# A change to a kernel

A Trainium2 kernel in Tile for eight cores. Each change is traced through the code before it is run; then its result is given, and at the end why.

## The inputs

From the reference program:

~~~python
D_MODEL = 1024
BATCH = 1
SEQ = 512
DEPTH = 2
D_MIX = D_MODEL
D_A = D_MIX // 2
D_B = D_MIX - D_A
G_A = 8
DG_A = D_A // G_A
H_B = 8
DH_B = D_B // H_B
CHUNK = 128
Q_BLOCK = 128
PROJ_COLS = 2 * D_A + 3 * D_B
PEER_HEADS = 8
PEER_DK = 128
PEER_HALF = PEER_DK // 2
N_KEYS = 128
N_EXPERTS = N_KEYS * N_KEYS
PEER_TOPK = 16
PEER_TOK_BLOCK = 128
EPS = 1e-6
kernel_name = "hybrid_gmlp_stickbreak_peer_adaln"
_drawn_inputs = setup_float32
def setup_float32(seed: int = 0) -> dict:
    key = jax.random.key(0)
    ks = jax.random.split(key, 20)
    f = jnp.float32
    L = DEPTH
    x = jax.random.normal(ks[0], (BATCH, SEQ, D_MODEL), f)
    c = jax.random.normal(ks[1], (BATCH, D_MODEL), f)
    ada_w = jax.random.normal(ks[2], (L, D_MODEL, 6 * D_MODEL), f) * (0.5 * D_MODEL ** -0.5)
    ada_b = jax.random.normal(ks[3], (L, 6 * D_MODEL), f) * 0.02
    norm1_g = 1.0 + 0.02 * jax.random.normal(ks[4], (L, D_MODEL), f)
    norm2_g = 1.0 + 0.02 * jax.random.normal(ks[5], (L, D_MODEL), f)
    w_in = jax.random.normal(ks[6], (L, D_MODEL, PROJ_COLS), f) * D_MODEL ** -0.5
    sgu_w = jax.random.normal(ks[7], (L, G_A, CHUNK, CHUNK), f) * CHUNK ** -0.5
    sgu_b = 1.0 + 0.02 * jax.random.normal(ks[8], (L, G_A, CHUNK), f)
    out_norm_a = 1.0 + 0.02 * jax.random.normal(ks[9], (L, D_A), f)
    out_norm_b = 1.0 + 0.02 * jax.random.normal(ks[10], (L, D_B), f)
    w_out = jax.random.normal(ks[11], (L, D_MIX, D_MODEL), f) * D_MIX ** -0.5
    peer_wq = jax.random.normal(ks[12], (L, D_MODEL, PEER_HEADS * PEER_DK), f) * D_MODEL ** -0.5
    peer_k1 = jax.random.normal(ks[13], (L, N_KEYS, PEER_HALF), f) * PEER_HALF ** -0.5
    peer_k2 = jax.random.normal(ks[14], (L, N_KEYS, PEER_HALF), f) * PEER_HALF ** -0.5
    peer_u = jax.random.normal(ks[15], (L, N_EXPERTS, D_MODEL), f) * D_MODEL ** -0.5
    peer_v = jax.random.normal(ks[16], (L, N_EXPERTS, D_MODEL), f) * PEER_HEADS ** -0.5
    final_g = 1.0 + 0.02 * jax.random.normal(ks[17], (D_MODEL,), f)
    return {"x": x, "c": c, "ada_w": ada_w, "ada_b": ada_b, "norm1_g": norm1_g,
            "norm2_g": norm2_g, "w_in": w_in, "sgu_w": sgu_w, "sgu_b": sgu_b,
            "out_norm_a": out_norm_a, "out_norm_b": out_norm_b, "w_out": w_out,
            "peer_wq": peer_wq, "peer_k1": peer_k1, "peer_k2": peer_k2,
            "peer_u": peer_u, "peer_v": peer_v, "final_g": final_g}
def setup_float32(seed=0):
    import zlib
    import numpy as np
    out = dict(_drawn_inputs(seed))
    spreads = {}
    factors = {'norm1_g': 4.634,
     'norm2_g': 4.761,
     'sgu_b': 8.0,
     'out_norm_a': 6.804,
     'out_norm_b': 6.781,
     'final_g': 2.866}
    for name, (base, spread) in spreads.items():
        noise = np.random.default_rng([zlib.crc32(name.encode()), seed]).standard_normal(out[name].shape)
        drawn = base * np.exp(spread * noise) if base else spread * noise
        out[name] = __import__('jax').numpy.asarray(drawn.astype(out[name].dtype))
    for name, factor in factors.items():
        out[name] = (out[name] * factor).astype(out[name].dtype)
    return out
def setup_inputs():
    return {k: jnp.asarray(v).astype(jnp.bfloat16) for k, v in setup_float32(0).items()}
~~~

## The kernel

This version passes the check below.

~~~python
from concourse import bass, mybir
from concourse.kernels.custom_comms import mesh
F32 = mybir.dt.float32
BF = mybir.dt.bfloat16
HF = mybir.dt.float16
U32 = mybir.dt.uint32
AF = mybir.ActivationFunctionType
ALU = mybir.AluOpType
AX = mybir.AxisListType
CORES = ("core_a", "core_b", "hbm")
GROUPS = [list(range(8))]
EPS = 1e-6
NEG = -3.0e38
RECTS = ((0, 1, 16), (1, 1, 8), (2, 2, 5), (4, 4, 3), (8, 8, 1))
NC = sum(a * b for _, a, b in RECTS)
def input_shard_spec():
    return {
        "c": (None, CORES),
        "ada_w": (None, CORES, None),
        "sgu_w": (None, CORES, None, None),
        "sgu_b": (None, CORES, None),
        "out_norm_a": (None, CORES),
        "out_norm_b": (None, CORES),
        "peer_u": (None, CORES, None),
        "peer_v": (None, CORES, None),
    }
def kernel(tc, ins, outs):
    from contextlib import ExitStack
    with ExitStack() as es:
        _Kernel(tc, ins, outs, es).run()
class _Kernel:
    def __init__(self, tc, ins, outs, es):
        self.tc, self.nc, self.out = tc, tc.nc, outs[0]
        self.i = {k: v for k, v in ins.items()}
        self.sb = es.enter_context(tc.sbuf_pool(name="sb", bufs=1))
        self.ps = es.enter_context(tc.psum_pool(name="ps", bufs=1))
    def t(self, shape, dt, tag, bufs=1):
        return self.sb.tile(shape, dt, name=tag, tag=tag, bufs=bufs)
    def p(self, tag, dt=F32, shape=(128, 512)):
        n = {"m": 3, "u": 2, "v": 2, "g": 1}[tag]
        return self.ps.tile(list(shape), dt, name="ps_" + tag, tag=tag, bufs=n)
    def consts(self):
        nc = self.nc
        g = nc.gpsimd
        def sel(ap, pattern, base, cm, op, fill):
            g.affine_select(out=ap, in_=ap, pattern=pattern, base=base, channel_multiplier=cm, compare_op=op, fill=fill)
        self.ident = self.t([128, 128], BF, "ident")
        nc.vector.memset(self.ident[:], 1.0)
        sel(self.ident[:], [[-1, 128]], 0, 1, ALU.is_equal, 0.0)
        self.ones = self.t([128, 128], BF, "ones")
        nc.vector.memset(self.ones[:], 1.0)
        self.onesn = self.t([128, 128], BF, "onesn")
        nc.vector.memset(self.onesn[:], -1.0)
        self.trin = self.t([128, 128], BF, "trin")
        nc.vector.memset(self.trin[:], -1.0)
        sel(self.trin[:], [[-1, 128]], 0, 1, ALU.is_gt, 0.0)
        self.iota2 = self.t([128, 128, 2], BF, "iota2")
        g.iota(self.iota2[:], pattern=[[1, 128], [0, 2]], base=0, channel_multiplier=0, allow_small_or_imprecise_dtypes=True)
        self.iotac = self.t([128, NC], F32, "iotac")
        g.iota(self.iotac[:], pattern=[[1, NC]], base=0, channel_multiplier=0, allow_small_or_imprecise_dtypes=True)
        self.maskh = self.t([128, 4], BF, "maskh")
        nc.vector.memset(self.maskh[:], 1.0)
        sel(self.maskh[:], [[-32, 4]], 0, 1, ALU.is_ge, 0.0)
        sel(self.maskh[:], [[32, 4]], 31, -1, ALU.is_ge, 0.0)
        self.r32 = self.t([128, 32], BF, "r32")
        nc.vector.memset(self.r32[:], 0.0)
        for h in range(4):
            sel(self.r32[:], [[-1, 32]], -32 * h, 1, ALU.not_equal, 1.0)
        self.eps = self.t([128, 1], F32, "eps")
        nc.vector.memset(self.eps[:], EPS)
    def load_params(self):
        nc, i = self.nc, self.i
        p1 = self.t([45, 128], BF, "p1")
        d = nc.sync.dma_start
        d(out=p1[44:45, :], in_=i["c"][:, :])
        d(out=p1[0:16, :], in_=i["norm1_g"][:, :].rearrange("l (k p) -> (l k) p", p=128))
        d(out=p1[16:32, :], in_=i["norm2_g"][:, :].rearrange("l (k p) -> (l k) p", p=128))
        d(out=p1[32:40, :], in_=i["final_g"][:].rearrange("(k p) -> k p", p=128))
        d(out=p1[40:42, 0:64], in_=i["out_norm_a"][:, :])
        d(out=p1[40:42, 64:128], in_=i["out_norm_b"][:, :])
        d(out=p1[42:44, :], in_=i["sgu_b"][:, 0, :])
        p2 = self.t([96, 128], BF, "p2")
        d(out=p2[:], in_=i["ada_b"][:, :].rearrange("l (k p) -> (l k) p", p=128))
        ps = self.p("m", BF, (128, 1024))
        nc.tensor.transpose(ps[:, 0:45], p1[:], self.ident[0:45, 0:45])
        nc.tensor.transpose(ps[:, 64:160], p2[:], self.ident[0:96, 0:96])
        self.par = self.t([128, 45], F32, "par")
        self.adab = self.t([128, 96], F32, "adab")
        nc.vector.tensor_copy(self.par[:], ps[:, 0:45])
        nc.vector.tensor_copy(self.adab[:], ps[:, 64:160])
        c = self.par[:, 44:45]
        e = self.t([128, 1], F32, "ce")
        nc.scalar.activation(e[:], c, AF.Exp, scale=-1.0)
        nc.vector.tensor_scalar(e[:], e[:], 1.0, None, ALU.add)
        nc.vector.reciprocal(e[:], e[:])
        self.cact = self.t([128, 1], HF, "cact")
        nc.vector.tensor_tensor(self.cact[:], e[:], c, ALU.mult)
    def load_x(self):
        nc = self.nc
        pid = nc.sync.partition_id()
        self.xT = []
        for b in range(2):
            xo = self.t([32, 1024], BF, "xo", 1)
            nc.sync.dma_start(out=xo[:], in_=self.i["x"][0, bass.ds(pid * 32 + 256 * b, 32), :])
            ps = self.p("m", BF, (128, 1024))
            for k in range(8):
                nc.tensor.transpose(ps[:, 32 * k:32 * k + 32], xo[:, 128 * k:128 * k + 128], self.ident[0:32, 0:32])
            xT = self.t([128, 8, 32], F32, "xT", 4)
            nc.vector.tensor_copy(xT[:].rearrange("p k t -> p (k t)"), ps[:, 0:256])
            self.xT.append(xT)
    def load_ada(self, l):
        nc = self.nc
        parts = []
        for q in range(4):
            a = self.t([128, 1536], BF, "w4", 4)
            nc.sync.dma_start(out=a[:], in_=self.i["ada_w"][l, :, 1536 * q:1536 * q + 1536])
            parts.append(a)
        return parts
    def mods(self, l, halves):
        nc = self.nc
        ps = self.p("m")
        for n in range(48):
            a = halves[n // 12]
            o = (n % 12) * 128
            nc.tensor.matmul(ps[:, n:n + 1], lhsT=a[:, o:o + 128], rhs=self.cact[:], start=True, stop=True)
        mp = self.t([128, 48], F32, "modp", 2)
        nc.vector.tensor_copy(mp[:], ps[:, 0:48])
        ma = self.t([128, 8, 48], F32, "moda", 1)
        mesh.tile_mesh_allgather_device(self.tc, ma[:], mp[:], "R p f -> S p R f", replica_groups=GROUPS)
        m = self.t([128, 6, 8], F32, f"mod{l}")
        mf = m[:].rearrange("p j k -> p (j k)")
        nc.vector.tensor_reduce(mf, ma[:].rearrange("p r c -> p c r"), AX.X, ALU.add)
        nc.vector.tensor_tensor(mf, mf, self.adab[:, 48 * l:48 * l + 48], ALU.add)
        a1 = self.t([128, 8], F32, f"a1_{l}")
        a2 = self.t([128, 8], F32, f"a2_{l}")
        nc.vector.scalar_tensor_tensor(a1[:], m[:, 1, :], 1.0, self.par[:, 8 * l:8 * l + 8], ALU.add, ALU.mult)
        nc.vector.scalar_tensor_tensor(a2[:], m[:, 4, :], 1.0, self.par[:, 16 + 8 * l:24 + 8 * l], ALU.add, ALU.mult)
        self.mod[l], self.a1[l], self.a2[l] = m, a1, a2
    def load_win(self, l):
        nc = self.nc
        pid = nc.sync.partition_id()
        w = self.t([128, 8, 5, 64], BF, "win", 1)
        src = self.i["w_in"][l, :, :].rearrange("(k p) (f r c) -> p k f (r c)", p=128, f=5, c=64)
        for slot, f in enumerate((0, 1, 4, 2, 3)):
            nc.sync.dma_start(out=w[:, :, slot, :], in_=src[:, :, f, bass.ds(pid * 64, 64)])
        self.win[l] = w
    def load_small(self):
        nc = self.nc
        self.wc, self.kk = [], []
        for l in range(2):
            s = self.t([128, 128], BF, "sguw", 2)
            nc.sync.dma_start(out=s[:], in_=self.i["sgu_w"][l, 0, :, :])
            nc.gpsimd.affine_select(out=s[:], in_=s[:], pattern=[[-1, 128]], base=0, channel_multiplier=1, compare_op=ALU.is_ge, fill=0.0)
            k = self.t([128, 128], BF, "knat", 2)
            nc.sync.dma_start(out=k[:, 0:64], in_=self.i["peer_k1"][l, :, :])
            nc.sync.dma_start(out=k[:, 64:128], in_=self.i["peer_k2"][l, :, :])
            ps = self.p("m", BF, (128, 1024))
            nc.tensor.transpose(ps[:, 0:128], s[:], self.ident[:])
            nc.tensor.transpose(ps[:, 128:256], k[:], self.ident[:])
            w = self.t([128, 128], BF, f"wc{l}")
            kt = self.t([128, 128], BF, f"kk{l}")
            nc.vector.tensor_copy(w[:], ps[:, 0:128])
            nc.vector.tensor_copy(kt[:], ps[:, 128:256])
            self.wc.append(w)
            self.kk.append(kt)
    def load_sq(self, name, l):
        nc = self.nc
        w = self.t([128, 8, 1024], BF, name, 1)
        s = self.i[name][l, :, :]
        for q in range(8):
            if name == "w_out":
                nc.sync.dma_start(out=w[0:64, q, :], in_=s[64 * q:64 * q + 64, :])
                nc.sync.dma_start(out=w[64:128, q, :], in_=s[512 + 64 * q:576 + 64 * q, :])
            else:
                nc.sync.dma_start(out=w[:, q, :], in_=s[128 * q:128 * q + 128, :])
        return w
    def load_u(self, l):
        nc = self.nc
        self.UT[l] = []
        for e in range(16):
            un = self.t([128, 1024], BF, "unat", 2)
            nc.sync.dma_start(out=un[:], in_=self.i["peer_u"][l, 128 * e:128 * e + 128, :])
            ps = self.p("m", BF, (128, 1024))
            for k in range(8):
                nc.tensor.transpose(ps[:, 128 * k:128 * k + 128], un[:, 128 * k:128 * k + 128], self.ident[:])
            ut = self.t([128, 8, 128], BF, "UT", 16)
            if e % 2 == 0:
                nc.vector.tensor_copy(ut[:].rearrange("p k e -> p (k e)"), ps[:])
            else:
                nc.scalar.copy(ut[:].rearrange("p k e -> p (k e)"), ps[:])
            self.UT[l].append(ut)
    def load_v(self, l):
        nc = self.nc
        self.V[l] = []
        for e in range(16):
            v = self.t([128, 1024], BF, "V", 16)
            nc.sync.dma_start(out=v[:], in_=self.i["peer_v"][l, 128 * e:128 * e + 128, :])
            self.V[l].append(v)
    def rstd(self, out, in_, n):
        nc = self.nc
        pp, s = in_.start_partition(), in_.shape[0]
        nc.scalar.activation(out, in_, AF.Ln, bias=self.eps[pp:pp + s, :], scale=1.0 / n)
        nc.scalar.activation(out, out, AF.Exp, scale=-0.5)
    def norm(self, xT, a, sh, out):
        nc = self.nc
        sq = self.t([128, 256], BF, "nsq", 1)
        nc.scalar.square(sq[:], xT[:].rearrange("p k t -> p (k t)"))
        ps = self.p("m")
        for k in range(8):
            nc.tensor.matmul(ps[:, 0:32], lhsT=self.ones[:], rhs=sq[:, 32 * k:32 * k + 32], start=k == 0, stop=k == 7)
        r = self.t([128, 32], F32, "nr", 2)
        self.rstd(r[:], ps[:, 0:32], 1024.0)
        tmp = self.t([128, 8, 32], F32, "ntmp", 2)
        nc.vector.tensor_tensor(tmp[:], xT[:], r[:].unsqueeze(1).to_broadcast([128, 8, 32]), ALU.mult)
        ab = a.unsqueeze(2).to_broadcast([128, 8, 32])
        if sh is None:
            nc.vector.tensor_tensor(out, tmp[:], ab, ALU.mult)
            return
        nc.vector.tensor_tensor(tmp[:], tmp[:], ab, ALU.mult)
        nc.vector.tensor_tensor(out, tmp[:], sh.unsqueeze(2).to_broadcast([128, 8, 32]), ALU.add)
    def gather(self, hT, tag):
        H = self.t([128, 8, 8, 32], HF, "H", 3)
        mesh.tile_mesh_allgather_device(self.tc, H[:], hT[:], "R p k t -> S p k R t", replica_groups=GROUPS)
        return H
    def pre(self, l, b):
        hT = self.t([128, 8, 32], HF, "hT", 2)
        self.norm(self.xT[b], self.a1[l][:], self.mod[l][:, 0, :], hT[:])
        self.H[b] = self.gather(hT, "H")
    def mix(self, l, b):
        nc = self.nc
        H, win = self.H[b], self.win[l]
        if b == 0:
            self.kT = self.t([64, 512], HF, "kT", 2)
            self.vb = []
        ps = self.p("m")
        for k in range(8):
            nc.tensor.matmul(ps[:, 0:256], lhsT=win[:, k, 3:5, :], rhs=H[:, k, :, :], start=k == 0, stop=k == 7)
        qT = self.t([64, 256], HF, "qT", 2)
        nc.scalar.mul(qT[:], ps[0:64, 0:256], 0.125)
        nc.vector.tensor_copy(self.kT[:, 256 * b:256 * b + 256], ps[64:128, 0:256])
        pt = self.p("m")
        for tt in range(2):
            for k in range(8):
                nc.tensor.matmul(pt[:, 192 * tt:192 * tt + 192], lhsT=H[:, k, 4 * tt:4 * tt + 4, :], rhs=win[:, k, 0:3, :],
                                 start=k == 0, stop=k == 7)
        ptv = pt[:, 0:384].rearrange("p (t c) -> p t c", t=2)
        vb = self.t([128, 2, 64], HF, "vb", 4)
        nc.vector.tensor_copy(vb[:], ptv[:, :, 128:192])
        self.vb += [vb[:, 0, :], vb[:, 1, :]]
        uv = self.t([128, 2, 128], F32, "uv", 1)
        nc.scalar.activation(uv[:], ptv[:, :, 0:128], AF.Gelu_apprx_tanh)
        ymix = self.t([128, 256], HF, "ymix", 2)
        ptab, ltab = [], []
        for jp in range(b + 1):
            diag = jp == b
            w = 384 if diag else 512
            zp = self.p("m")
            for j in (0, 1):
                t0 = 128 if diag and j else 0
                nc.tensor.matmul(zp[:, 256 * j:256 * j + 256 - t0], lhsT=self.kT[:, 256 * jp + 128 * j:256 * jp + 128 * j + 128],
                                 rhs=qT[:, t0:256], start=True, stop=True)
            ab = self.t([128, 512], F32, "att_a", 1)
            nc.scalar.activation(ab[:, 0:w], zp[:, 0:w], AF.Abs)
            nc.scalar.activation(ab[:, 0:w], ab[:, 0:w], AF.Exp, scale=-1.0)
            nc.scalar.activation(ab[:, 0:w], ab[:, 0:w], AF.Ln, bias=1.0)
            sp = self.t([128, 512], BF, "att_sp", 2)
            nc.vector.scalar_tensor_tensor(sp[:, 0:w], zp[:, 0:w], 0.0, ab[:, 0:w], ALU.max, ALU.add)
            ls = self.t([128, 512], BF, "att_ls", 2)
            nc.vector.scalar_tensor_tensor(ls[:, 0:w], zp[:, 0:w], 0.0, ab[:, 0:w], ALU.min, ALU.subtract)
            if diag:
                self.causal(sp, 0.0)
                self.causal(ls, -1.0e30)
            ptab.append(sp)
            ltab.append(ls)
        aT = []
        for jp in range(b + 1):
            diag = jp == b
            w = 384 if diag else 512
            pp = self.p("m")
            for j in (0, 1):
                t0 = 128 if diag and j else 0
                o = pp[:, 256 * j:256 * j + 256 - t0]
                terms = [(self.trin, ptab[jp][:, 256 * j:256 * j + 256 - t0], t0)]
                for j2 in range(2 * jp + j + 1, 2 * b + 2):
                    u0 = 128 if j2 == 2 * b + 1 else 0
                    c0 = 256 * (j2 % 2)
                    terms.append((self.onesn, ptab[j2 // 2][:, c0:c0 + 256 - u0], u0))
                nc.tensor.matmul(o, lhsT=self.ident[:], rhs=ltab[jp][:, 256 * j:256 * j + 256 - t0], start=True, stop=False)
                for n, (wt, rh, u0) in enumerate(terms):
                    nc.tensor.matmul(pp[:, 256 * j + u0 - t0:256 * j + 256 - t0], lhsT=wt[:], rhs=rh, start=False,
                                     stop=n == len(terms) - 1)
            a = self.t([128, 512], HF, "att_p", 2)
            nc.scalar.activation(a[:, 0:w], pp[:, 0:w], AF.Exp)
            aT.append(a)
        yp = self.p("m")
        for j in range(2 * b + 2):
            t0 = 128 if j == 2 * b + 1 else 0
            c0 = 256 * (j % 2)
            nc.tensor.matmul(yp[64:128, t0:256], lhsT=self.vb[j], rhs=aT[j // 2][:, c0:c0 + 256 - t0],
                             start=j == 0, stop=j == 2 * b + 1)
        sq = self.t([128, 256], BF, "ysq", 1)
        nc.scalar.square(sq[64:128, :], yp[64:128, 0:256])
        sp2 = self.p("m")
        nc.tensor.matmul(sp2[64:128, 0:256], lhsT=self.ones[64:128, 0:64], rhs=sq[64:128, :], start=True, stop=True)
        ry = self.t([128, 256], F32, "ry", 1)
        self.rstd(ry[64:128, :], sp2[64:128, 0:256], 64.0)
        nc.vector.scalar_tensor_tensor(ymix[64:128, :], yp[64:128, 0:256], self.par[64:128, 40 + l:41 + l], ry[64:128, :],
                                       ALU.mult, ALU.mult)
        st = self.t([128, 2, 6], F32, "bnst", 2)
        mv = self.t([128, 2, 2], F32, "bnmv", 2)
        for tt in range(2):
            nc.vector.bn_stats(st[:, tt, :], uv[:, tt, 64:128])
            nc.vector.bn_aggr(mv[:, tt, :], st[:, tt, :])
        rv = self.t([128, 2], F32, "rv", 2)
        self.rstd(rv[:], mv[:, :, 1], 1.0)
        vn = self.t([128, 2, 64], BF, "vn", 2)
        for tt in range(2):
            nc.vector.tensor_scalar(vn[:, tt, :], uv[:, tt, 64:128], mv[:, tt, 0:1], rv[:, tt:tt + 1], ALU.subtract, ALU.mult)
        sg = self.p("m")
        nc.tensor.matmul(sg[:, 0:128], lhsT=self.wc[l][:], rhs=vn[:].rearrange("p t c -> p (t c)"), start=True, stop=True)
        ya = self.t([128, 2, 64], F32, "ya", 1)
        nc.vector.scalar_tensor_tensor(ya[:], sg[:, 0:128].rearrange("p (t c) -> p t c", t=2), self.par[:, 42 + l:43 + l],
                                       uv[:, :, 0:64], ALU.add, ALU.mult)
        ysq = self.t([128, 2, 64], F32, "yasq", 1)
        nc.vector.tensor_tensor(ysq[:], ya[:], ya[:], ALU.mult)
        ss = self.t([128, 2], F32, "yass", 2)
        nc.vector.tensor_reduce(ss[:], ysq[:], AX.X, ALU.add)
        ra = self.t([128, 2], F32, "ra", 2)
        self.rstd(ra[:], ss[:], 64.0)
        yn = self.t([128, 2, 64], BF, "yn", 2)
        nc.vector.tensor_tensor(yn[:], ya[:], ra[:].unsqueeze(2).to_broadcast([128, 2, 64]), ALU.mult)
        tp = self.p("m", BF, (128, 1024))
        for tt in range(2):
            nc.tensor.transpose(tp[0:64, 128 * tt:128 * tt + 128], yn[:, tt, :], self.ident[:])
        nc.vector.tensor_scalar(ymix[0:64, :], tp[0:64, 0:256], self.par[0:64, 40 + l:41 + l], None, ALU.mult)
        Y = self.t([128, 8, 32], HF, "Y", 2)
        mesh.tile_mesh_alltoall_device(self.tc, Y[:], ymix[:].rearrange("p (r t) -> p r t", r=8), "R p S f -> S p R f",
                                       replica_groups=GROUPS)
        self.Y[b] = Y
    def causal(self, tl, fill):
        for c0 in (0, 256):
            self.nc.gpsimd.affine_select(out=tl[:, c0:c0 + 128], in_=tl[:, c0:c0 + 128], pattern=[[1, 128]], base=0,
                                         channel_multiplier=-1, compare_op=ALU.is_gt, fill=fill)
    def post(self, l, b):
        nc = self.nc
        Y = self.Y[b]
        ps = self.p("m")
        for k in range(8):
            for r in range(8):
                nc.tensor.matmul(ps[:, 32 * k:32 * k + 32], lhsT=self.wout[:, r, 128 * k:128 * k + 128], rhs=Y[:, r, :],
                                 start=r == 0, stop=r == 7)
        self.residual(b, ps, self.mod[l][:, 2, :])
        hT = self.t([128, 8, 32], HF, "h2T", 2)
        self.norm(self.xT[b], self.a2[l][:], self.mod[l][:, 3, :], hT[:])
        self.h2T[b] = hT
        self.H2[b] = self.gather(hT, "H2")
    def residual(self, b, ps, gate):
        nc = self.nc
        tmp = self.t([128, 8, 32], F32, "ntmp", 2)
        nc.vector.tensor_tensor(tmp[:], ps[:, 0:256].rearrange("p (k t) -> p k t", k=8),
                                gate.unsqueeze(2).to_broadcast([128, 8, 32]), ALU.mult)
        x2 = self.t([128, 8, 32], F32, "xT", 4)
        nc.vector.tensor_tensor(x2[:], tmp[:], self.xT[b][:], ALU.add)
        self.xT[b] = x2
    def router(self, l, b):
        nc = self.nc
        v = nc.vector
        hT = self.h2T[b]
        ps = self.p("m")
        for h in range(8):
            for k in range(8):
                nc.tensor.matmul(ps[:, 32 * h:32 * h + 32], lhsT=self.wq[:, k, 128 * h:128 * h + 128], rhs=hT[:, k, :],
                                 start=k == 0, stop=k == 7)
        qT = self.t([128, 256], HF, "rq", 1)
        nc.scalar.copy(qT[:], ps[:, 0:256])
        S = []
        for w in range(2):
            sp = self.p("m")
            for h in range(8):
                hp, g = h % 4, h // 4
                nc.tensor.matmul(sp[32 * hp:32 * hp + 32, 128 * g:128 * g + 128], lhsT=qT[64 * w:64 * w + 64, 32 * h:32 * h + 32],
                                 rhs=self.kk[l][64 * w:64 * w + 64, :], start=True, stop=True, tile_position=(64 * w, 32 * hp))
            s = self.t([128, 2, 128], F32, "rs", 2)
            nc.scalar.copy(s[:].rearrange("p g n -> p (g n)"), sp[:, 0:256])
            S.append(s)
        vals = self.t([128, 2, 2, 16], F32, "rv16", 2)
        idx = self.t([128, 2, 2, 16], U32, "ri16", 2)
        for g in range(2):
            for w in range(2):
                self.top16(vals[:, w, g, :], idx[:, w, g, :], S[w][:, g, :], 128)
        idf = self.t([128, 2, 2, 16], F32, "rif", 2)
        v.tensor_copy(idf[:], idx[:])
        v.tensor_scalar(idf[:, 0], idf[:, 0], 128.0, None, ALU.mult)
        cand = self.t([128, 2, NC], F32, "cand", 1)
        cidx = self.t([128, 2, NC], F32, "cidx", 1)
        off = 0
        for j, n1, n2 in RECTS:
            for dst, src in ((cand, vals), (cidx, idf)):
                v.tensor_tensor(dst[:, :, off:off + n1 * n2].rearrange("p g (a b) -> p g a b", a=n1),
                                src[:, 0, :, j:j + n1].unsqueeze(3).to_broadcast([128, 2, n1, n2]),
                                src[:, 1, :, 0:n2].unsqueeze(2).to_broadcast([128, 2, n1, n2]), ALU.add)
            off += n1 * n2
        top = self.t([128, 2, 16], F32, "ctop", 2)
        pos = self.t([128, 2, 16], U32, "cpos", 2)
        for g in range(2):
            self.top16(top[:, g, :], pos[:, g, :], cand[:, g, :], NC)
        posf = self.t([128, 2, 16], F32, "cposf", 2)
        v.tensor_copy(posf[:], pos[:])
        ci = self.t([128, 2, 16], F32, "ci", 2)
        for g in range(2):
            eq = self.t([128, 16, NC], F32, "w4", 4)
            v.tensor_tensor(eq[:], posf[:, g, :].unsqueeze(2).to_broadcast([128, 16, NC]),
                            self.iotac[:].unsqueeze(1).to_broadcast([128, 16, NC]), ALU.is_equal)
            v.tensor_tensor(eq[:], eq[:], cidx[:, g, :].unsqueeze(1).to_broadcast([128, 16, NC]), ALU.mult)
            v.tensor_reduce(ci[:, g, :], eq[:], AX.X, ALU.add)
        ciu = self.t([128, 2, 16], U32, "ciu", 2)
        v.tensor_copy(ciu[:], ci[:])
        i12 = self.t([128, 2, 2, 16], U32, "i12", 2)
        v.tensor_single_scalar(i12[:, 0], ciu[:], 7, ALU.logical_shift_right)
        v.tensor_single_scalar(i12[:, 1], ciu[:], 127, ALU.bitwise_and)
        qgk = self.t([128, 3, 2, 16], BF, "qgk", 2)
        v.tensor_copy(qgk[:, 1:3], i12[:])
        ex = self.t([128, 2, 16], F32, "ex", 2)
        v.tensor_tensor(ex[:], top[:], top[:, :, 0:1].to_broadcast([128, 2, 16]), ALU.subtract)
        nc.scalar.activation(ex[:], ex[:], AF.Exp)
        es = self.t([128, 2], F32, "es", 2)
        v.tensor_reduce(es[:], ex[:], AX.X, ALU.add)
        v.reciprocal(es[:], es[:])
        v.tensor_tensor(qgk[:, 0], ex[:], es[:].unsqueeze(2).to_broadcast([128, 2, 16]), ALU.mult)
        E = self.t([128, 6, 4, 16], BF, "E", 1)
        v.tensor_tensor(E[:], qgk[:].rearrange("p q g k -> p (q g) k").unsqueeze(2).to_broadcast([128, 6, 4, 16]),
                        self.maskh[:].unsqueeze(1).unsqueeze(3).to_broadcast([128, 6, 4, 16]), ALU.mult)
        tp = self.p("m")
        for q in range(3):
            for g in range(2):
                nc.tensor.matmul(tp[64 * g:64 * g + 64, 32 * q:32 * q + 32], lhsT=E[:, 2 * q + g, :, :], rhs=self.r32[:],
                                 start=True, stop=True, tile_position=(0, 64 * g))
        hk = self.t([128, 3, 32], BF, "hk", 2)
        v.tensor_copy(hk[:].rearrange("p q t -> p (q t)"), tp[:, 0:96])
        sh = [128, 8, 128, 2]
        Gs = self.t([128, 128, 32], BF, "Gs", 1)
        for th in range(2):
            hv = hk[:, :, 16 * th:16 * th + 16].rearrange("p q (a b) -> p q a b", b=2)
            oh = []
            for q in (1, 2):
                o = self.t(sh, BF, "w4", 4)
                v.tensor_tensor(o[:], self.iota2[:].unsqueeze(1).to_broadcast(sh), hv[:, q].unsqueeze(2).to_broadcast(sh),
                                ALU.is_equal)
                oh.append(o)
            v.tensor_tensor(oh[0][:], oh[0][:], hv[:, 0].unsqueeze(2).to_broadcast(sh), ALU.mult)
            for tq in range(4):
                pg = self.p("g")
                for n in range(4):
                    tk = 4 * tq + n
                    nc.tensor.matmul(pg[:, 128 * n:128 * n + 128], lhsT=oh[1][:, tk // 2, :, tk % 2],
                                     rhs=oh[0][:, tk // 2, :, tk % 2], start=True, stop=True)
                t0 = 16 * th + 4 * tq
                dst = Gs[:, :, t0:t0 + 4].rearrange("p i t -> p t i")
                src = pg[:].rearrange("p (t i) -> p t i", t=4)
                if tq % 2:
                    v.tensor_copy(dst, src)
                else:
                    nc.scalar.copy(dst, src)
        Gr = self.t([128, 16, 8, 32], BF, "Gr", 1)
        gs = Gs[:].rearrange("p (r i) t -> p r i t", r=8)
        for q in range(2):
            mesh.tile_mesh_alltoall_device(self.tc, Gr[:, 8 * q:8 * q + 8], gs[:, :, 8 * q:8 * q + 8, :], "R p S i t -> S p i R t",
                                           replica_groups=GROUPS)
        self.Gr[b] = Gr
    def top16(self, vals, idx, src, n):
        v = self.nc.vector
        tmp = self.t([128, 128], F32, "t16", 2)
        v.max(vals[:, 0:8], src)
        v.max_index(idx[:, 0:8], vals[:, 0:8], src)
        v.match_replace(tmp[:, 0:n], vals[:, 0:8], src, NEG)
        v.max(vals[:, 8:16], tmp[:, 0:n])
        v.max_index(idx[:, 8:16], vals[:, 8:16], tmp[:, 0:n])
    def up(self, l, b):
        nc = self.nc
        H2 = self.H2[b]
        A = [self.t([128, 4, 256], BF, "A", 4) for _ in range(4)]
        for ep in range(8):
            ps = self.p("u")
            for s in range(2):
                for k in range(8):
                    nc.tensor.matmul(ps[:, 256 * s:256 * s + 256], lhsT=self.UT[l][2 * ep + s][:, k, :], rhs=H2[:, k, :, :],
                                     start=k == 0, stop=k == 7)
            nc.scalar.activation(A[ep // 2][:, 2 * (ep % 2):2 * (ep % 2) + 2, :].rearrange("p e t -> p (e t)"), ps[:],
                                 AF.Gelu_apprx_tanh)
        self.A[b] = A
    def down(self, l, b):
        nc = self.nc
        A, Gr = self.A[b], self.Gr[b]
        for q in range(4):
            nc.vector.tensor_tensor(A[q][:], A[q][:], Gr[:, 4 * q:4 * q + 4, :, :].rearrange("p i r t -> p i (r t)"), ALU.mult)
        ys = self.t([128, 8, 256], BF, "w4", 4)
        for kp in range(4):
            ps = self.p("v")
            for s in range(2):
                k = 2 * kp + s
                for e in range(16):
                    nc.tensor.matmul(ps[:, 256 * s:256 * s + 256], lhsT=self.V[l][e][:, 128 * k:128 * k + 128],
                                     rhs=A[e // 4][:, e % 4, :], start=e == 0, stop=e == 15)
            dst = ys[:, 2 * kp:2 * kp + 2, :].rearrange("p k t -> p (k t)")
            src = ps[:]
            if kp % 2:
                nc.vector.tensor_copy(dst, src)
            else:
                nc.scalar.copy(dst, src)
        yr = self.t([128, 8, 8, 32], BF, "yr", 1)
        mesh.tile_mesh_alltoall_device(self.tc, yr[:], ys[:].rearrange("p k (r t) -> p k r t", r=8), "R p k S t -> S p R k t",
                                       replica_groups=GROUPS)
        ps = self.p("m")
        for r in range(8):
            nc.tensor.matmul(ps[:, 0:256], lhsT=self.ident[:], rhs=yr[:, r, :, :], start=r == 0, stop=r == 7)
        self.residual(b, ps, self.mod[l][:, 5, :])
    def fin(self, b):
        nc = self.nc
        y = self.t([128, 8, 32], BF, "hT", 2)
        self.norm(self.xT[b], self.par[:, 32:40], None, y[:])
        ps = self.p("m", BF, (128, 1024))
        for k in range(8):
            nc.tensor.transpose(ps[0:32, 128 * k:128 * k + 128], y[:, k, :], self.ident[:])
        yo = self.t([32, 1024], BF, "xo", 1)
        nc.vector.tensor_copy(yo[:], ps[0:32, :])
        ya = self.t([32, 8, 1024], BF, ("peer_wq", "w_out")[b], 1)
        mesh.tile_mesh_allgather_device(self.tc, ya[:], yo[:], "R p f -> S p R f", replica_groups=GROUPS)
        nc.sync.dma_start(out=self.out[0, 256 * b:256 * b + 256, :].rearrange("(r p) d -> p r d", p=32), in_=ya[:])
    def run(self):
        self.mod, self.a1, self.a2 = {}, {}, {}
        self.win, self.UT, self.V = {}, {}, {}
        self.H, self.H2, self.h2T, self.Y, self.Gr, self.A = {}, {}, {}, {}, {}, {}
        self.consts()
        self.load_params()
        ada = self.load_ada(0)
        self.load_x()
        self.mods(0, ada)
        self.load_win(0)
        self.load_small()
        self.pre(0, 0)
        self.pre(0, 1)
        self.mods(1, self.load_ada(1))
        self.wout = self.load_sq("w_out", 0)
        self.mix(0, 0)
        self.load_u(0)
        self.wq = self.load_sq("peer_wq", 0)
        self.post(0, 0)
        self.load_v(0)
        self.router(0, 0)
        self.mix(0, 1)
        self.post(0, 1)
        self.up(0, 0)
        self.router(0, 1)
        self.load_win(1)
        self.wout = self.load_sq("w_out", 1)
        self.wq = self.load_sq("peer_wq", 1)
        self.down(0, 0)
        self.pre(1, 0)
        self.mix(1, 0)
        self.post(1, 0)
        self.up(0, 1)
        self.load_u(1)
        self.router(1, 0)
        self.down(0, 1)
        self.load_v(1)
        self.pre(1, 1)
        self.mix(1, 1)
        self.post(1, 1)
        self.up(1, 0)
        self.router(1, 1)
        self.down(1, 0)
        self.fin(0)
        self.up(1, 1)
        self.down(1, 1)
        self.fin(1)
~~~

## The check

Each version is built for the chip and then run in the instruction-level simulator with its race detector on. The run must end, and the outputs must be finite and agree with the reference within bounds. A version can fail by a data race, a semaphore race, a deadlock, NaN or inf, wrong values, a read of memory that it has not written, or a refusal by the build. The simulator fills memory that was never written with NaN and refuses most reads of bytes that still belong to an earlier tile. Tile gives a tile its slot at its first write; tiles of one tag take their slots in the order in which the code first writes them, while other ready work may be reordered; a deadlock over slots is found when the kernel is built.

## Change 1, to the kernel above

~~~diff
--- before.py
+++ after.py
@@ -10,9 +10,8 @@
 CORES = ("core_a", "core_b", "hbm")
 GROUPS = [list(range(8))]
 EPS = 1e-6
+LNEXP = "natural_log_exp_and_others"
 NEG = -3.0e38
-RECTS = ((0, 1, 16), (1, 1, 8), (2, 2, 5), (4, 4, 3), (8, 8, 1))
-NC = sum(a * b for _, a, b in RECTS)
 def input_shard_spec():
     return {
         "c": (None, CORES),
@@ -56,8 +55,10 @@
         sel(self.trin[:], [[-1, 128]], 0, 1, ALU.is_gt, 0.0)
         self.iota2 = self.t([128, 128, 2], BF, "iota2")
         g.iota(self.iota2[:], pattern=[[1, 128], [0, 2]], base=0, channel_multiplier=0, allow_small_or_imprecise_dtypes=True)
-        self.iotac = self.t([128, NC], F32, "iotac")
-        g.iota(self.iotac[:], pattern=[[1, NC]], base=0, channel_multiplier=0, allow_small_or_imprecise_dtypes=True)
+        self.iotac = self.t([128, 16], BF, "iotac")
+        g.iota(self.iotac[:], pattern=[[1, 16]], base=0, channel_multiplier=0, allow_small_or_imprecise_dtypes=True)
+        self.cand = self.t([128, 2, 7, 16], F32, "cand")
+        nc.vector.memset(self.cand[:], NEG)
         self.maskh = self.t([128, 4], BF, "maskh")
         nc.vector.memset(self.maskh[:], 1.0)
         sel(self.maskh[:], [[-32, 4]], 0, 1, ALU.is_ge, 0.0)
@@ -97,10 +98,10 @@
         nc.vector.tensor_tensor(self.cact[:], e[:], c, ALU.mult)
     def load_x(self):
         nc = self.nc
-        pid = nc.sync.partition_id()
+        pid = self.pid
         self.xT = []
         for b in range(2):
-            xo = self.t([32, 1024], BF, "xo", 1)
+            xo = self.t([32, 1024], BF, "w4", 4)
             nc.sync.dma_start(out=xo[:], in_=self.i["x"][0, bass.ds(pid * 32 + 256 * b, 32), :])
             ps = self.p("m", BF, (128, 1024))
             for k in range(8):
@@ -125,7 +126,7 @@
             nc.tensor.matmul(ps[:, n:n + 1], lhsT=a[:, o:o + 128], rhs=self.cact[:], start=True, stop=True)
         mp = self.t([128, 48], F32, "modp", 2)
         nc.vector.tensor_copy(mp[:], ps[:, 0:48])
-        ma = self.t([128, 8, 48], F32, "moda", 1)
+        ma = self.t([128, 8, 48], F32, "w4", 4)
         mesh.tile_mesh_allgather_device(self.tc, ma[:], mp[:], "R p f -> S p R f", replica_groups=GROUPS)
         m = self.t([128, 6, 8], F32, f"mod{l}")
         mf = m[:].rearrange("p j k -> p (j k)")
@@ -138,7 +139,7 @@
         self.mod[l], self.a1[l], self.a2[l] = m, a1, a2
     def load_win(self, l):
         nc = self.nc
-        pid = nc.sync.partition_id()
+        pid = self.pid
         w = self.t([128, 8, 5, 64], BF, "win", 1)
         src = self.i["w_in"][l, :, :].rearrange("(k p) (f r c) -> p k f (r c)", p=128, f=5, c=64)
         for slot, f in enumerate((0, 1, 4, 2, 3)):
@@ -178,16 +179,17 @@
         nc = self.nc
         self.UT[l] = []
         for e in range(16):
-            un = self.t([128, 1024], BF, "unat", 2)
+            un = self.t([128, 1024], BF, "unat", 3)
             nc.sync.dma_start(out=un[:], in_=self.i["peer_u"][l, 128 * e:128 * e + 128, :])
             ps = self.p("m", BF, (128, 1024))
             for k in range(8):
                 nc.tensor.transpose(ps[:, 128 * k:128 * k + 128], un[:, 128 * k:128 * k + 128], self.ident[:])
             ut = self.t([128, 8, 128], BF, "UT", 16)
-            if e % 2 == 0:
-                nc.vector.tensor_copy(ut[:].rearrange("p k e -> p (k e)"), ps[:])
+            dst = ut[:].rearrange("p k e -> p (k e)")
+            if e % 2:
+                nc.vector.tensor_copy(dst, ps[:])
             else:
-                nc.scalar.copy(ut[:].rearrange("p k e -> p (k e)"), ps[:])
+                nc.scalar.copy(dst, ps[:])
             self.UT[l].append(ut)
     def load_v(self, l):
         nc = self.nc
@@ -248,7 +250,7 @@
         nc.vector.tensor_copy(vb[:], ptv[:, :, 128:192])
         self.vb += [vb[:, 0, :], vb[:, 1, :]]
         uv = self.t([128, 2, 128], F32, "uv", 1)
-        nc.scalar.activation(uv[:], ptv[:, :, 0:128], AF.Gelu_apprx_tanh)
+        self.gelu_exp(uv[:], ptv[:, :, 0:128])
         ymix = self.t([128, 256], HF, "ymix", 2)
         ptab, ltab = [], []
         for jp in range(b + 1):
@@ -337,6 +339,15 @@
         mesh.tile_mesh_alltoall_device(self.tc, Y[:], ymix[:].rearrange("p (r t) -> p r t", r=8), "R p S f -> S p R f",
                                        replica_groups=GROUPS)
         self.Y[b] = Y
+    def gelu_exp(self, out, z):
+        nc = self.nc
+        a = self.t([128, 2, 128], F32, "ge_a", 1)
+        nc.scalar.activation(a[:], z, AF.Square, scale=0.044715 ** 0.5)
+        nc.vector.scalar_tensor_tensor(a[:], a[:], 1.0, z, ALU.add, ALU.mult)
+        nc.vector.tensor_scalar(a[:], a[:], -50.0, None, ALU.max)
+        nc.scalar.activation(a[:], a[:], AF.Exp, scale=-1.5957691216057308)
+        nc.vector.tensor_scalar(a[:], a[:], 1.0, None, ALU.add)
+        nc.vector.tensor_tensor(out, z, a[:], ALU.divide)
     def causal(self, tl, fill):
         for c0 in (0, 256):
             self.nc.gpsimd.affine_select(out=tl[:, c0:c0 + 128], in_=tl[:, c0:c0 + 128], pattern=[[1, 128]], base=0,
@@ -388,38 +399,35 @@
         for g in range(2):
             for w in range(2):
                 self.top16(vals[:, w, g, :], idx[:, w, g, :], S[w][:, g, :], 128)
-        idf = self.t([128, 2, 2, 16], F32, "rif", 2)
+        idf = self.t([128, 2, 2, 16], BF, "rif", 2)
         v.tensor_copy(idf[:], idx[:])
-        v.tensor_scalar(idf[:, 0], idf[:, 0], 128.0, None, ALU.mult)
-        cand = self.t([128, 2, NC], F32, "cand", 1)
-        cidx = self.t([128, 2, NC], F32, "cidx", 1)
-        off = 0
-        for j, n1, n2 in RECTS:
-            for dst, src in ((cand, vals), (cidx, idf)):
-                v.tensor_tensor(dst[:, :, off:off + n1 * n2].rearrange("p g (a b) -> p g a b", a=n1),
-                                src[:, 0, :, j:j + n1].unsqueeze(3).to_broadcast([128, 2, n1, n2]),
-                                src[:, 1, :, 0:n2].unsqueeze(2).to_broadcast([128, 2, n1, n2]), ALU.add)
-            off += n1 * n2
+        cand = self.cand
+        v.tensor_tensor(cand[:, :, 0:4, :], vals[:, 0, :, 0:4].unsqueeze(3).to_broadcast([128, 2, 4, 16]),
+                        vals[:, 1].unsqueeze(2).to_broadcast([128, 2, 4, 16]), ALU.add)
+        v.tensor_tensor(cand[:, :, 4:7, 4:16], vals[:, 0, :, 4:16].unsqueeze(2).to_broadcast([128, 2, 3, 12]),
+                        vals[:, 1, :, 0:3].unsqueeze(3).to_broadcast([128, 2, 3, 12]), ALU.add)
         top = self.t([128, 2, 16], F32, "ctop", 2)
         pos = self.t([128, 2, 16], U32, "cpos", 2)
         for g in range(2):
-            self.top16(top[:, g, :], pos[:, g, :], cand[:, g, :], NC)
-        posf = self.t([128, 2, 16], F32, "cposf", 2)
-        v.tensor_copy(posf[:], pos[:])
-        ci = self.t([128, 2, 16], F32, "ci", 2)
-        for g in range(2):
-            eq = self.t([128, 16, NC], F32, "w4", 4)
-            v.tensor_tensor(eq[:], posf[:, g, :].unsqueeze(2).to_broadcast([128, 16, NC]),
-                            self.iotac[:].unsqueeze(1).to_broadcast([128, 16, NC]), ALU.is_equal)
-            v.tensor_tensor(eq[:], eq[:], cidx[:, g, :].unsqueeze(1).to_broadcast([128, 16, NC]), ALU.mult)
-            v.tensor_reduce(ci[:, g, :], eq[:], AX.X, ALU.add)
-        ciu = self.t([128, 2, 16], U32, "ciu", 2)
-        v.tensor_copy(ciu[:], ci[:])
-        i12 = self.t([128, 2, 2, 16], U32, "i12", 2)
-        v.tensor_single_scalar(i12[:, 0], ciu[:], 7, ALU.logical_shift_right)
-        v.tensor_single_scalar(i12[:, 1], ciu[:], 127, ALU.bitwise_and)
+            self.top16(top[:, g, :], pos[:, g, :], cand[:, g, :, :].rearrange("p a b -> p (a b)"), 112)
+        ab = self.t([128, 4, 2, 16], U32, "pab", 1)
+        v.tensor_scalar(ab[:, 0], pos[:], 4, 3, ALU.logical_shift_right, ALU.bitwise_and)
+        v.tensor_single_scalar(ab[:, 1], pos[:], 15, ALU.bitwise_and)
+        v.tensor_single_scalar(ab[:, 2], pos[:], 6, ALU.logical_shift_right)
+        v.tensor_tensor(ab[:, 3], ab[:, 0], ab[:, 1], ALU.bitwise_xor)
+        v.tensor_tensor(ab[:, 3], ab[:, 3], ab[:, 2], ALU.mult)
+        v.tensor_tensor(ab[:, 0:2], ab[:, 0:2], ab[:, 3].unsqueeze(1).to_broadcast([128, 2, 2, 16]), ALU.bitwise_xor)
+        jj = self.t([128, 2, 32], BF, "pjj", 1)
+        v.tensor_copy(jj[:], ab[:, 0:2].rearrange("p w g k -> p w (g k)"))
         qgk = self.t([128, 3, 2, 16], BF, "qgk", 2)
-        v.tensor_copy(qgk[:, 1:3], i12[:])
+        for w in range(2):
+            eq = self.t([128, 2, 16, 16], BF, "peq", 1)
+            ef = eq[:].rearrange("p g k j -> p (g k) j")
+            v.tensor_tensor(ef, self.iotac[:].unsqueeze(1).to_broadcast([128, 32, 16]),
+                            jj[:, w].unsqueeze(2).to_broadcast([128, 32, 16]), ALU.is_equal)
+            v.tensor_tensor(eq[:], eq[:], idf[:, w].unsqueeze(2).to_broadcast([128, 2, 16, 16]), ALU.mult)
+            with nc.allow_low_precision("one nonzero term, an integer below 128"):
+                v.tensor_reduce(qgk[:, 1 + w].rearrange("p g k -> p (g k)"), ef, AX.X, ALU.add)
         ex = self.t([128, 2, 16], F32, "ex", 2)
         v.tensor_tensor(ex[:], top[:], top[:, :, 0:1].to_broadcast([128, 2, 16]), ALU.subtract)
         nc.scalar.activation(ex[:], ex[:], AF.Exp)
@@ -447,7 +455,10 @@
                 v.tensor_tensor(o[:], self.iota2[:].unsqueeze(1).to_broadcast(sh), hv[:, q].unsqueeze(2).to_broadcast(sh),
                                 ALU.is_equal)
                 oh.append(o)
-            v.tensor_tensor(oh[0][:], oh[0][:], hv[:, 0].unsqueeze(2).to_broadcast(sh), ALU.mult)
+            for z in range(4):
+                e = v if th == 0 else nc.gpsimd
+                e.tensor_tensor(oh[0][:, 2 * z:2 * z + 2], oh[0][:, 2 * z:2 * z + 2],
+                                hv[:, 0, 2 * z:2 * z + 2].unsqueeze(2).to_broadcast([128, 2, 128, 2]), ALU.mult)
             for tq in range(4):
                 pg = self.p("g")
                 for n in range(4):
@@ -457,7 +468,7 @@
                 t0 = 16 * th + 4 * tq
                 dst = Gs[:, :, t0:t0 + 4].rearrange("p i t -> p t i")
                 src = pg[:].rearrange("p (t i) -> p t i", t=4)
-                if tq % 2:
+                if tq == 1:
                     v.tensor_copy(dst, src)
                 else:
                     nc.scalar.copy(dst, src)
@@ -478,21 +489,28 @@
     def up(self, l, b):
         nc = self.nc
         H2 = self.H2[b]
-        A = [self.t([128, 4, 256], BF, "A", 4) for _ in range(4)]
+        A = self.t([128, 16, 256], BF, "A", 1)
         for ep in range(8):
             ps = self.p("u")
             for s in range(2):
                 for k in range(8):
                     nc.tensor.matmul(ps[:, 256 * s:256 * s + 256], lhsT=self.UT[l][2 * ep + s][:, k, :], rhs=H2[:, k, :, :],
                                      start=k == 0, stop=k == 7)
-            nc.scalar.activation(A[ep // 2][:, 2 * (ep % 2):2 * (ep % 2) + 2, :].rearrange("p e t -> p (e t)"), ps[:],
-                                 AF.Gelu_apprx_tanh)
+            dst = A[:, 2 * ep:2 * ep + 2, :].rearrange("p e t -> p (e t)")
+            if ep % 2:
+                nc.vector.tensor_copy(dst, ps[:])
+            else:
+                nc.scalar.copy(dst, ps[:])
+        last = nc.scalar.activation(A[:], A[:], AF.Gelu_apprx_tanh)
+        with self.tc.issue_after(last.ins):
+            nc.scalar.preload_act_table_set(LNEXP)
         self.A[b] = A
     def down(self, l, b):
         nc = self.nc
         A, Gr = self.A[b], self.Gr[b]
         for q in range(4):
-            nc.vector.tensor_tensor(A[q][:], A[q][:], Gr[:, 4 * q:4 * q + 4, :, :].rearrange("p i r t -> p i (r t)"), ALU.mult)
+            a4 = A[:, 4 * q:4 * q + 4, :]
+            nc.vector.tensor_tensor(a4, a4, Gr[:, 4 * q:4 * q + 4, :, :].rearrange("p i r t -> p i (r t)"), ALU.mult)
         ys = self.t([128, 8, 256], BF, "w4", 4)
         for kp in range(4):
             ps = self.p("v")
@@ -500,7 +518,7 @@
                 k = 2 * kp + s
                 for e in range(16):
                     nc.tensor.matmul(ps[:, 256 * s:256 * s + 256], lhsT=self.V[l][e][:, 128 * k:128 * k + 128],
-                                     rhs=A[e // 4][:, e % 4, :], start=e == 0, stop=e == 15)
+                                     rhs=A[:, e, :], start=e == 0, stop=e == 15)
             dst = ys[:, 2 * kp:2 * kp + 2, :].rearrange("p k t -> p (k t)")
             src = ps[:]
             if kp % 2:
@@ -521,12 +539,14 @@
         ps = self.p("m", BF, (128, 1024))
         for k in range(8):
             nc.tensor.transpose(ps[0:32, 128 * k:128 * k + 128], y[:, k, :], self.ident[:])
-        yo = self.t([32, 1024], BF, "xo", 1)
+        yo = self.t([32, 1024], BF, "w4", 4)
         nc.vector.tensor_copy(yo[:], ps[0:32, :])
         ya = self.t([32, 8, 1024], BF, ("peer_wq", "w_out")[b], 1)
         mesh.tile_mesh_allgather_device(self.tc, ya[:], yo[:], "R p f -> S p R f", replica_groups=GROUPS)
         nc.sync.dma_start(out=self.out[0, 256 * b:256 * b + 256, :].rearrange("(r p) d -> p r d", p=32), in_=ya[:])
     def run(self):
+        self.pid = self.nc.sync.partition_id()
+        self.nc.scalar.preload_act_table_set(LNEXP)
         self.mod, self.a1, self.a2 = {}, {}, {}
         self.win, self.UT, self.V = {}, {}, {}
         self.H, self.H2, self.h2T, self.Y, self.Gr, self.A = {}, {}, {}, {}, {}, {}
@@ -537,37 +557,37 @@
         self.mods(0, ada)
         self.load_win(0)
         self.load_small()
+        self.wout = self.load_sq("w_out", 0)
+        self.wq = self.load_sq("peer_wq", 0)
         self.pre(0, 0)
         self.pre(0, 1)
-        self.mods(1, self.load_ada(1))
-        self.wout = self.load_sq("w_out", 0)
         self.mix(0, 0)
-        self.load_u(0)
-        self.wq = self.load_sq("peer_wq", 0)
         self.post(0, 0)
-        self.load_v(0)
         self.router(0, 0)
         self.mix(0, 1)
         self.post(0, 1)
+        self.load_u(0)
+        self.load_v(0)
+        self.mods(1, self.load_ada(1))
+        self.load_win(1)
         self.up(0, 0)
         self.router(0, 1)
-        self.load_win(1)
         self.wout = self.load_sq("w_out", 1)
         self.wq = self.load_sq("peer_wq", 1)
         self.down(0, 0)
         self.pre(1, 0)
         self.mix(1, 0)
         self.post(1, 0)
+        self.router(1, 0)
         self.up(0, 1)
         self.load_u(1)
-        self.router(1, 0)
         self.down(0, 1)
         self.load_v(1)
         self.pre(1, 1)
         self.mix(1, 1)
         self.post(1, 1)
+        self.router(1, 1)
         self.up(1, 0)
-        self.router(1, 1)
         self.down(1, 0)
         self.fin(0)
         self.up(1, 1)
~~~

### Trace

1. The diff, hunk by hunk:
- Constants: `LNEXP` added; `RECTS` and `NC` removed.
- `consts`: `iotac` becomes [128,16] bf16; a lasting `self.cand` [128,2,7,16] is filled with `NEG`.
- `load_x`: pid from `self.pid`; `xo` moves from its own tag (bufs 1) to tag `w4` (bufs 4).
- `mods`: `ma` moves from `moda` to `w4`.
- `load_win`: `self.pid`.
- `load_u`: `unat` 2 to 3 slots; the copy engines swap parity.
- `mix`: `gelu_exp` on VectorE and ScalarE with tag `ge_a`.
- `router`: new candidate grid, index decoding on u32, tags `pab`, `pjj`, `peq`; a gate multiply in four pieces, on GpSimd for `th` 1; copies rebalanced.
- `up` and `down`: `A` is one [128,16,256] tile, bufs 1; one Gelu over it, then a table preload behind it.
- `fin`: `yo` in `w4`.
- `run`: pid and preload first; `w_out`, `peer_wq`, `load_u`, `load_v`, `mods(1)`, `load_win(1)`, `router(1,0)` and `router(1,1)` move.

2. Names. `LNEXP` is used in `run` and `up` and defined at the top. `self.pid` is set on the first line of `run`, before `load_x` and `load_win`. `NC` and `RECTS` have no reader left: `iotac`, `cand`, `cidx` and `top16(..., NC)` are all rewritten. `self.cand` is memset in `consts`, before any router.

3. Candidate grid. Rows 0 to 3 take `vals[:, 0, :, 0:4]` against all 16 of the second list. Rows 4 to 6, columns 4 to 15, take the second list's 0 to 2 against the first list's 4 to 15. A pair in the top 16 needs (j1+1)(j2+1) ≤ 16; with j1 = 4 that allows j2 ≤ 2, so the cover is complete and has no duplicates. Columns 0 to 3 of rows 4 to 6 keep `NEG` and are never overwritten. The flattened row has 112 elements; `t16` has 128.

4. Decoding. For pos = 37: (37>>4)&3 = 2, 37&15 = 5, 37>>6 = 0; the xor mask is 0, giving (2,5). For pos = 4·16+9 = 73: row 0, column 9, flag 1; the mask is 0^9 = 9, and xor swaps to (9,0), that is j1 = 9, j2 = 0. For pos = 111: 2, 15, flag 1 gives (15,2). Right in each case. Keys are below 128, exact in bf16, and the reduce has one nonzero term under `allow_low_precision`.

5. `gelu_exp`: a = z(1+0.044715z²), clamped below at -50, then exp(-1.5958a) is at most about e^79.8 ≈ 4.5e34, finite; z/(1+that) is the tanh form. Each VectorE instruction has one PSUM input (`z`), the other in SBUF, as the Trainium skill's PSUM page allows. `a` is SBUF. No overflow.

6. GpSimd multiply: `oh[0]` and `hk` (via `hv`) are both SBUF tiles, so the rule that GpSimd cannot touch PSUM is kept. The dependency of the matmuls on the four pieces is tracked by Tile.

7. Slots of `w4`, in order of first writes. `run` still reads `ada = self.load_ada(0)`, `self.load_x()`, `self.mods(0, ada)`; no hunk touches these lines. `load_ada` writes `a` for q = 0, 1, 2, 3 under `"w4", 4`: writes 1 to 4, taking all four slots. Then `load_x` for b = 0 writes `xo` by `nc.sync.dma_start(out=xo[:], ...)`: write 5 of `w4`. Question: who frees a slot for it? The only readers of the ada tiles are the matmuls in `mods`, `lhsT=a[:, o:o + 128]` with `a = halves[n // 12]`. Ada part 0 is released only after n = 0 to 11 have run.

8. Can those matmuls run before `load_x`? Their output is `ps = self.p("m")`, tag `m` with 3 slots. First writes on `m`: (1) `load_params`, transposes of `p1`, `p2`; (2) `load_x` b = 0, transposes of `xo`; (3) `load_x` b = 1; (4) `mods(0)`. Tiles of one tag are first written in code order, so write 4 must come after writes 2 and 3. Write 2 reads `xo`, so it needs the DMA of step 7. The chain: `xo` DMA waits for a `w4` slot, the slot waits for `mods(0)` matmuls n = 0 to 11, those wait behind the `m` tile of `load_x`, whose transposes wait for `xo`. That is a closed cycle.

9. Could anything break the cycle? `cact`, which `mods` needs, comes from `load_params` and is available, so the matmuls are data-ready, but their tile of tag `m` cannot be taken ahead of the two of `load_x`. A fifth `w4` slot does not exist: every request for that tag states 4. Before the change `xo` had tag `xo` with one slot, so b = 0 was loaded independently of `w4` and b = 1 waited only for b = 0's transposes. The hunk that moves `xo` is the one that ties the tags together. No reorder of `load_x` ahead of `load_ada(0)` appears in the `run` hunks.

10. `ma` in `w4`. In `mods(0)` it would be write 7; ada slots free after the matmuls, and `ma` follows those matmuls, so alone it closes. In `mods(1)` the four ada tiles come first, their matmuls need only `m` slots whose earlier tiles belong to `load_u` and earlier work, then `ma` takes a freed slot. No cycle there.

11. Moved routers. `Gr` has one slot. `router(1,0)`'s alltoall waits for the multiplies of `down(0,1)`, which need `A` from `up(0,1)`; `up` uses tag `u`, `UT` and `H2`, none held by that wait. `Gs` of `router(1,0)` needs the exchange of `router(0,1)`, freed by `down(0,0)`. `router(1,1)` against `up(1,0)` is the same shape. `A` at bufs 1: each `up` follows the previous `down` in code. `H` at 3: write 4 (`post(0,1)`) needs `mix(0,0)`, which is earlier. These close.

12. `win` for layer 1 follows `mix(0,1)`; `w_out` and `peer_wq` for layer 1 follow `post(0,1)` and `router(0,1)`. The internals of the mesh helpers are not printed, so remote writes into reused `w4` slots cannot be checked.

13. Weighing: the arithmetic and the later orders hold. The one fault is the cycle between `w4` and `m` at the start of `run`, present on every schedule that keeps first writes of a tag in code order, and found when the kernel is built. The forecast is a deadlock over slots.

Verdict before the run: it deadlocks (chance of passing: 12 in 100).

### Result

The version deadlocked.

~~~text
concourse.bass_interp.DeadlockException: Deadlock detected!
Tile w4_170 (needed by I-171, InstDMACopy from kernel.py::105) is waiting for a slot of tag 'w4' (without tag= or offset=, a tile's tag is its name) of pool 'sb' (bufs=4); all of that tag's slots are held by w4_162, w4_164, w4_166, w4_168.
Tile unat_1102 (needed by I-1103, InstDMACopy from kernel.py::183) is waiting for a slot of tag 'unat' (without tag= or offset=, a tile's tag is its name) of pool 'sb' (bufs=3); all of that tag's slots are held by unat_1063, unat_1076, unat_1089.
Tile w_out_1776 (needed by I-1777, InstDMACopy from kernel.py::173) is waiting for a slot of tag 'w_out' (without tag= or offset=, a tile's tag is its name) of pool 'sb' (bufs=1); all of that tag's slots are held by w_out_294.
Tile peer_wq_1793 (needed by I-1794, InstDMACopy from kernel.py::176) is waiting for a slot of tag 'peer_wq' (without tag= or offset=, a tile's tag is its name) of pool 'sb' (bufs=1); all of that tag's slots are held by peer_wq_311.
Tile V_2962 (needed by I-2963, InstDMACopy from kernel.py::199) is waiting for a slot of tag 'V' (without tag= or offset=, a tile's tag is its name) of pool 'sb' (bufs=16); all of that tag's slots are held by V_1271, V_1273, V_1275, V_1277, V_1279, V_1281, V_1283, V_1285, V_1287, V_1289, V_1291, V_1293, V_1295, V_1297, V_1299, V_1301.
If the tiles on a line above must be live at the same time, raise bufs= for their tag or give some of them another tag.
Core 0, ins I-173, InstMatmult from kernel.py::108 deadlocked waiting for instruction I-171, InstDMACopy from kernel.py::105 to complete in instruction I-173
Core 0, ins I-174, InstMatmult from kernel.py::108 deadlocked waiting for instruction I-171, InstDMACopy from kernel.py::105 to complete in instruction I-174
Core 0, ins I-174, InstMatmult from kernel.py::108 deadlocked waiting for instruction I-173, InstMatmult from kernel.py::108 to start in instruction I-174
[cut]
~~~

## Trying a fix

Steps 7 and 8 name this fault: `w4_170` is the first `xo`; `w4_162`, `w4_164`, `w4_166` and `w4_168` are the four ada parts. I-173 and I-174 are its waiting transposes. The repair puts both `xo` first writes ahead of the ada ones, keeping the shared tag.

~~~diff
--- before.py
+++ after.py
@@ -553,6 +553,6 @@
         self.consts()
         self.load_params()
+        self.load_x()
         ada = self.load_ada(0)
-        self.load_x()
         self.mods(0, ada)
         self.load_win(0)
~~~

The two `xo` tiles become writes 1 and 2 of `w4`, released by transposes that need no ada tile. Ada parts three and four take their slots after that, and `ma` is write 7, after the matmuls. The order on `m` stays. No space is added. The other tags in the message wait downstream. What remains is a second fault hidden so far, in the slot reuse by exchanges or in the new router arithmetic. Chance of passing: 77 in 100.

The patched version stopped with an error in the simulator.

~~~text
concourse.bass_interp.WorkerFailure: Worker process crashed during simulation: 1 (exit code 1), 2 (exit code 1), 3 (exit code 1), 4 (exit code 1), 5 (exit code 1), 6 (exit code 1), 7 (exit code 1), 8 (exit code 1)
Worker 1 raised NotImplementedError: DVE TensorTensor wait:S[DVE_88]>=36 out=[dt.float32@uv_404_set:[[256, 128], [1, 256]]] in=[dt.float32@ps_m_385_set:[[512, 128], [192, 2], [1, 128]], dt.float32@ge_a_405_set:[[256, 128], [1, 256]]] op=AluOpType.divide  update:S[DVE_88]++1 layer=timed_kernel: divide has no VectorE implementation on trn2 (neuron-cc rejects it); use GpSimd
(The other workers' errors are in this exception's `raised`, and on stderr.)
~~~

### A second try, on top of the first

The first fault is gone: the build ends and the simulator now runs, so the new error was hidden behind the deadlock. Workers 1 to 8 all crashed; the message prints worker 1's error. A VectorE TensorTensor with `op=AluOpType.divide` has no implementation on trn2. Its output `uv_404`, its PSUM input `ps_m_385` with steps 192 and 1, and `ge_a_405` identify the last line of `gelu_exp`, added by the change for both halves of `ptv[:, :, 0:128]`. The message offers GpSimd, but `z` lies in PSUM, which the Trainium skill's PSUM page closes to GpSimd. The repair therefore has to form the quotient on VectorE: `reciprocal` in place on `ge_a`, then a multiply by `z`. The kernel already does this for `ce` in `load_params`. No other printed line uses `ALU.divide`.

~~~diff
--- before.py
+++ after.py
@@ -348,5 +348,6 @@
         nc.scalar.activation(a[:], a[:], AF.Exp, scale=-1.5957691216057308)
         nc.vector.tensor_scalar(a[:], a[:], 1.0, None, ALU.add)
-        nc.vector.tensor_tensor(out, z, a[:], ALU.divide)
+        nc.vector.reciprocal(a[:], a[:])
+        nc.vector.tensor_tensor(out, z, a[:], ALU.mult)
     def causal(self, tl, fill):
         for c0 in (0, 256):
~~~

The denominator lies between 1 and about 4.5e34, so its reciprocal stays finite and above 2e-35, within the normal fp32 range. The product differs from the quotient by rounding only. `ge_a` is fp32 in SBUF, `z` is the single PSUM input, and no tile is added. The remaining risk is another unsupported form or a wrong value in the router, which runs after this line, or a race in reused slots of `w4`. Chance of passing: 80 in 100.

The patched version passed the check.

The passing run bears out both causes: the reordered loads break the ring, and `reciprocal` with a multiply replaces the refused divide. The patch cures the faults for the check; the patched version was not run on a chip. It gives up an overlap: ada parts three and four now wait for the transposes of the two `xo` tiles. Another tag for `xo`, if it fits in SBUF, would keep the old load order.

## Why change 1 failed

Tiles of one tag get their first writes in the order of the code, a rule given with the check. A tile on a full tag therefore must not be one that the readers that release its slot have to wait for; here they had to, through tag `m`. Before the change, `xo` had its own tag with one slot, so its loads needed no ada tile to be released.

The second fault obeys a different rule: VectorE has no divide on trn2, as the simulator's message says. The engine that the message offers instead cannot read PSUM, where `z` lies. The patch builds the quotient on VectorE from a reciprocal and a multiplication. The second try says that it has to be formed on VectorE, which is too strict: `z` could also be copied to SBUF first and multiplied by the reciprocal on GpSimd.

On a chip. The build stops while the instructions are being ordered, so no program exists and nothing reaches a chip.

The trace in hindsight. The forecast was right, and by the real cause, which steps 7 and 8 decided. The result settles step 9's question: nothing breaks the ring.

Two steps fall short on `gelu_exp`. Step 5 checks its range and its PSUM inputs but not whether VectorE has the divide. It also gives each VectorE instruction `z` as a PSUM input, while the two `tensor_scalar` lines read only `a`, in SBUF; the limit of one PSUM input is still kept. Step 13 then speaks of one fault, but the deadlock hid a second one, the divide.

The numbers hold when recounted: `ma` is write 7 (4 + 2 + 1), pos 73 decodes to (9,0), pos 111 to (15,2), the row has 7·16 = 112 elements, and exp(79.8) is about 4.5e34.

Step 11's close on the moved routers fits the later pass, which keeps that order. Step 12 leaves open the remote writes into reused `w4` slots; the deadlock did not test them, while the patched version keeps `ma` in `w4` and passed with the race detector on.

To carry over. When a tile is moved to a shared tag, count the tag's first writes in code order. If all slots are already held, check whether the readers that release one must themselves wait for the moved tile, through its data or, as here, through another tag's first-write order. A deadlock over slots stops the build before the simulator runs, so check separately that each new operation exists on its engine.
